# A change to a kernel

A Trainium2 kernel in raw Bass. Each change is traced through the code before it is run; then its result is given, and at the end why.

## The inputs

From the reference program:

~~~python
D_MODEL = 1024
BATCH = 1
SEQ = 512
DEPTH = 1
D_MIX = D_MODEL
D_A = D_MIX // 2
D_B = D_MIX - D_A
HEAD_DIM = 64
N_GROUPS_A = D_A // HEAD_DIM
N_GROUPS_B = D_B // HEAD_DIM
K_SHORT = 3
K_CONFORMER = 31
K_FFN = 3
D_FF = 2816
D_IN = 3 * D_A + 2 * D_B
RMS_EPS = 1e-6
LN_EPS = 1e-5
DEPTH_2 = 2
CHUNK = 64
N_MIXERS = 2
RET_HEADS = 4
RET_DK = D_MODEL // RET_HEADS
RET_DV = 2 * RET_DK
RET_QK = RET_HEADS * RET_DK
RET_VW = RET_HEADS * RET_DV
ROPE_BASE = 10000.0
ATT_HEADS = 16
ATT_DH = D_MODEL // ATT_HEADS
PAST_CHUNKS = 8
BAND_PAST = PAST_CHUNKS * CHUNK
BAND = (PAST_CHUNKS + 1) * CHUNK
MAX_REL = 256
REL_TABLE = MAX_REL + CHUNK
D_FF_2 = 4 * D_MODEL
EPS = 1e-6
_drawn_inputs = setup_inputs
def setup_inputs(seed=0):
    out = dict(first_inputs(seed))
    for name, value in second_inputs(seed + 1).items():
        if name != "x":
            out[name + "_2"] = value
    return out
def setup_inputs(seed=0):
    import zlib
    import numpy as np
    out = dict(_drawn_inputs(seed))
    spreads = {}
    factors = {'ln_b_b': 4.739,
     'ret_gn_g_2': 13.802,
     'att_rel_bias_2': 64.0,
     'mlp_norm_g_2': 4.615,
     'att_w_in_2': 3.485,
     'att_w_out_2': 3.43}
    for name, (base, spread) in spreads.items():
        noise = np.random.default_rng([zlib.crc32(name.encode()), seed]).standard_normal(out[name].shape)
        drawn = base * np.exp(spread * noise) if base else spread * noise
        out[name] = __import__('jax').numpy.asarray(drawn.astype(out[name].dtype))
    for name, factor in factors.items():
        out[name] = (out[name] * factor).astype(out[name].dtype)
    return out
~~~

## The kernel

This version passes the check below. Parts that the changes do not touch are left out, as marked.

~~~python
from contextlib import ExitStack
import concourse.bass as bass
from concourse import mybir
import numpy as np
F32 = mybir.dt.float32
F32R = mybir.dt.float32r
ALU = mybir.AluOpType
ACT = mybir.ActivationFunctionType
P = 128
SEQ = 512
D = 1024
KT = D // P
ST = SEQ // P
# ... lines 14 to 33 left out
                  ("mlp_norm_g_2", 16), ("final_norm_g_2", 8), ("conv_b_w", 124), ("conv_ffn_w", 66)):
    ROWS[_name] = (_at, _n)
    _at += _n
N_ROWS = _at
TENSOR_TAPS = 11
# ... lines 39 to 47 stand in the diff
TURNED = ((4, 0, 512), (5, 512, 512), (6, 1024, 256))
SCORES = {0: (2, 0), 2: (2, 128), 3: (3, 0), 1: (6, 256)}
K4_ORDER = [0, 2, 1, 3, 4, 6, 5, 7]
NATURAL = list(range(KT))
def taps_after(u):
# ... lines 53 to 61 left out
class Counts:
    def __init__(self, engine, sems):
        self.engine = engine
# ... lines 65 to 67 left out
    def made(self, sem, k=1):
        self.of[sem].n += k
        self.latest = sem
        return k
    def next(self, sem, k=1):
        self.of[sem].n += k
        return self.of[sem].value()
    def now(self, sem):
        return self.of[sem].value()
# ... lines 77 to 80 left out
        before = [x.n for x in every]
# ... lines 82 to 92 left out
def build(nc, phases, x_in, w_in, w_out, w_gate, w_up, w_down, ret_w_in, ret_w_out, att_w_in,
# ... lines 94 to 97 left out
    with ctx:
# ... lines 99 to 115 left out
        r_bc = sb("r_bc", [P, SEQ])
        ssq = sb("sum_of_squares", [P, SEQ])
        diag_rows = sb("diagonals", [P, SEQ])
        ident = sb("ident", [P, P])
        ones = sb("ones", [P, P])
        prm = sb("prm", [P, N_ROWS])
        cols = sb("cols", [P, 64])
        with ExitStack() as early:
            work = early.enter_context(nc.sbuf_tensor("work", [P, 8448], F32))
            tap_w = early.enter_context(nc.sbuf_tensor("tap_w", [P, 4, 2, P], F32))
        sb("work_in_attention", [P, 7176])
        ko = sb("k_odd", [P, 4, SEQ], F32R)
        ps = ctx.enter_context(nc.psum_tensor("ps", [P, 8, SEQ], F32))
        bias_dram = nc.dram_tensor("bias_by_query", (ATT_HEADS, P, SEQ), F32).ap()
        bias_rows = nc.dram_tensor("bias_rows", (ATT_HEADS, EXT), F32).ap()
        diag = diag_rows[:, :].rearrange("p (i c) -> p i c", i=ST)
        ms, root, rc, t4 = (cols[:, 4 * k:4 * k + 4] for k in range(4))
# ... lines 133 to 148 left out
        squares = part(5124, 4, SEQ)
# ... lines 150 to 159 left out
        def sem(name):
            sems.append(ctx.enter_context(nc.semaphore(name)))
            return sems[-1]
        w_landed = [sem(f"w_landed{i}") for i in range(2)]
# ... lines 164 to 171 left out
        hi_made = sem("hi_made")
        curve_made = sem("curve_made")
        to_hi = sem("to_hi")
        to_curve = sem("to_curve")
        stats_in = sem("stats_in")
        stats_done = sem("stats_done")
# ... lines 178 to 189 left out
        ext_landed = sem("ext_landed")
        ext_built = sem("ext_built")
        ext_stored = sem("ext_stored")
        bias_spread = sem("bias_spread")
        tab_landed = sem("tab_landed")
# ... lines 195 to 200 stand in the diff
        conv_done = sem("conv_done")
        act_step = sem("act_step")
        k_copied = [sem(f"k_copied{t}") for t in range(2)]
        mix_copied = sem("mix_copied")
        mix_added = sem("mix_added")
        mix_ready = sem("mix_ready")
        turned_before_att = 4 * RET_HEADS if "ret" in phases else 0
        pt_before_att = ST * RET_HEADS if "ret" in phases else 0
# ... lines 209 to 211 left out
        def next_prep(f):
            k = phases.index(f) + 1
            if k == len(phases):
                return ("final", "final_norm_g_2", 0)
# ... lines 216 to 219 left out
        def _(sp):
            c = Counts(sp, sems)
            def load(matrix, k0, nk, c0, width):
                slot = c.block.n % 2
                if c.block.beyond(1):
                    sp.wait_ge(w_lo, 2 * c.block.value(-1))
# ... lines 226 to 228 left out
                src = matrix.rearrange("(k p) f -> p k f", p=P)[:, rows, wide]
                sp.dma_start(dst, src).then_inc(w_landed[slot], c.made(w_landed[slot], 16))
# ... lines 231 to 237 left out
            for f in phases:
                if f == "mix":
                    for j in range(2):
                        load(w_in, 0, KT, 3 * D_A + 256 * j, 256)
                        if j == 0:
                            n = KT // X_LOADS
                            sp.dma_start(x[:, 0:n, :], x_tiles[:, 0:n, :]).then_inc(x_landed[0], 16)
# ... lines 245 to 250 left out
                if f == "ffn":
                    def chunk(i, tiles=8):
                        for b in range(tiles // 2):
                            load(w_gate, 0, KT, i * 1024 + 256 * b, 256)
                            load(w_up, 0, KT, i * 1024 + 256 * b, 256)
# ... lines 256 to 258 left out
                if f == "ret":
                    def head(h):
                        load(ret_w_in, 0, KT, h * 256, 256)
                        load(ret_w_in, 0, KT, h * 256 + 1024, 256)
                        for k0 in (0, 4):
                            load(ret_w_in, k0, 4, h * 512 + 2048, 512)
                        for c0 in (4096, 4352):
                            load(ret_w_in, 0, KT, h * 512 + c0, 256)
                        outs_k4(ret_w_out, h * 4)
                    c.repeat(RET_HEADS, head)
                if f == "att":
                    def group(g):
                        for c0 in (0, 1024, 2048):
                            load(att_w_in, 0, KT, g * 256 + c0, 256)
# ... lines 273 to 277 left out
                    outs_k4(att_w_out, 4)
                if f in ("mlp0", "mlp1"):
                    m = int(f[-1])
                    def chunk(i, m=m):
                        for b in range(4):
                            load(w1[m], 0, KT, i * 1024 + 256 * b, 256)
# ... lines 284 to 291 stand in the diff
        def _(pool):
            c = Counts(pool, sems)
            nc.gpsimd.memset(ones[:, :], 1.0).then_inc(ones_set, 1)
            def pair(i):
                for slot in range(2):
                    for half in range(2):
                        pool.wait_ge(w_hi, c.next(w_hi))
                        cut = (slice(None), slot, slice(None), slice(HALF * half, HALF * (half + 1)))
# ... lines 300 to 305 stand in the diff
            banks = [4]
            def product(o, a, b, first, last):
                nc.tensor.matmul(o, a[0], b[0], start=first, stop=False, skip_group_check=True)
                nc.tensor.matmul(o, a[0], b[1], start=False, stop=False, skip_group_check=True)
                return nc.tensor.matmul(o, a[1], b[0], start=False, stop=last, skip_group_check=True)
            def weights(slot, width):
                return [t[:, slot, :].rearrange("p (k c) -> p k c", c=width) for t in (wh, wl)]
            def unit8(rhs, nk=KT, fresh=None, slot=None, half=None, ahead=1, between=None):
# ... lines 314 to 320 left out
                for k in range(nk):
# ... lines 322 to 324 left out
                    mm = product(ps[:, c.unit.n % banks[0], :], a, [t[:, k, :] for t in rhs], k == 0, k == nk - 1)
                mm.then_inc(unit_done, c.made(unit_done))
                c.unit.n += 1
            def unit4(rhs, k0, ready=None, fresh=False, bank0=None, last=None):
# ... lines 329 to 332 left out
                for m, k in [(m, k) for tiles in ((0, 1, 2), (3,)) for m in range(2) for k in tiles]:
# ... lines 334 to 339 left out
                    bank = (2 * half if bank0 is None else bank0) + m
                    mm = product(ps[:, bank, :], a, [t[:, k0 + k, :] for t in rhs], k == 0, k == 3)
                mm.then_inc(unit_done, c.made(unit_done))
                c.unit.n += 1
            def unit_v(lhs):
# ... lines 345 to 348 left out
                for m in range(2):
                    s = 2 * half + m
                    for k in range(KT):
                        a = [t[:, k, P * s:P * (s + 1)] for t in lhs]
                        mm = product(ps[:, c.unit.n % banks[0], 256 * m:256 * (m + 1)], a, [t[:, k, :] for t in w],
                                     k == 0, k == KT - 1)
                mm.then_inc(unit_done, c.made(unit_done))
                c.unit.n += 1
            def unit_value(n):
# ... lines 358 to 362 left out
                for s in (2 * half, 2 * half + 1):
                    for k in range(4):
                        a = [t[:, n // 2 * 4 + k, P * s:P * (s + 1)] for t in X]
                        mm = product(ps[:, s, :], a, [t[:, k, :] for t in w], n < 2 and k == 0, n >= 2 and k == 3)
                mm.then_inc(unit_done, c.made(unit_done))
                c.unit.n += 1
            def column_sums(src, col=0):
                for i in range(ST):
                    mm = nc.tensor.matmul(ps[:, 4, col + i:col + i + 1], src[:, P * i:P * (i + 1)], ones[:, 0:1],
                                          start=True, stop=True, skip_group_check=True)
                return mm
            def stats(second=None):
                pe.wait_ge(stats_in, c.next(stats_in))
                mm = column_sums(ssq)
# ... lines 377 to 387 stand in the diff
                order = order or list(range(nk))
                late = nk // 2
                for part in (order[:-late], order[-late:]):
                    for n in range(2):
                        if between and n and part[0] != order[0]:
                            between()
                        first = part[0] == order[0]
# ... lines 395 to 401 left out
                        for k in part:
# ... lines 403 to 405 left out
                            mm = product(ps[:, (c.unit.n + n) % banks[0], :], a, [t[:, k, :] for t in rhs],
                                         k == order[0], k == order[-1])
                        if not first:
                            mm.then_inc(unit_done, c.made(unit_done))
                c.unit.n += 2
            def first_units(order, double=False):
                unit_pair(X, order=order, ready=x_ready, fresh=True, between=lambda: stats(r_bc if double else None))
# ... lines 413 to 418 stand in the diff
                    unit8(X)
                    stats()
                    unit8(X, between=spread)
                    for u in range(4, MIX_UNITS):
                        unit8(X)
                        for g in taps_after(u):
# ... lines 425 to 427 left out
                            for m in range(2):
                                mm = nc.tensor.matmul(ps[:, 6 + m, :], tap_w[:, g % 4, m, :], upad[:, 2 + m, g:g + SEQ],
                                                      start=g == 0, stop=g == TENSOR_TAPS - 1, skip_group_check=True)
                            if g == TENSOR_TAPS - 1:
                                mm.then_inc(taps_done, c.made(taps_done))
                    unit4(H, 0, ready=hid_ready, fresh=True)
                    pe.wait_ge(conv_done, c.next(conv_done, 4))
                    for t in range(4):
                        mm = nc.tensor.matmul(ps[:, 5, :], ones[:, :], cacc[:, t, :], start=t == 0, stop=t == 3,
                                              skip_group_check=True)
                    mm.then_inc(stats_done, c.made(stats_done))
                    unit4(H, 0)
                    stats()
                    unit4(H, 0)
                    spread()
                    unit4(H, 0)
                    unit4(H, 4, ready=hid_ready)
                    for _ in range(3):
                        unit4(H, 4)
                    order = K4_ORDER
                if f == "ffn":
# ... lines 449 to 459 left out
                    order = NATURAL
                if f == "ret":
                    def head(h, first=False):
# ... lines 463 to 472 left out
                        for j in range(ST):
                            n = SEQ - P * j
                            for t in range(2):
                                mm = product(ps[:, 4 + j, 0:n], [v[:, t, P * j:P * (j + 1)] for v in (kh, kl)],
                                             [v[:, t, P * j:SEQ] for v in (qh, ql)], t == 0, t == 1)
                            mm.then_inc(scores_done, c.made(scores_done))
# ... lines 479 to 482 left out
                        for i in range(ST):
                            if i >= 2:
                                pe.wait_ge(o_copied, c.next(o_copied))
                            for j in range(i + 1):
                                at = BY_KEY[j] + P * (i - j)
                                mm = product(ps[:, 6 + i % 2, :], [v[:, at:at + P] for v in (pth, ptl)],
                                             [v[:, 4 + j, :] for v in (hh, hl)], j == 0, j == i)
                            mm.then_inc(mixed_done, c.made(mixed_done))
# ... lines 491 to 494 left out
                        for j in range(4):
                            for i in range(ST):
                                mm = nc.tensor.transpose(ps[:, 4 + j, P * i:P * (i + 1)],
                                                         o_sb[:, i, P * j:P * (j + 1)], ident[:, :])
                            mm.then_inc(turned, c.made(turned))
# ... lines 500 to 505 left out
                    order = K4_ORDER
                if f in ("mlp0", "mlp1"):
# ... lines 508 to 517 left out
                    order = NATURAL
                if f == "att":
# ... lines 520 to 525 left out
                    def scores(h):
# ... lines 527 to 532 left out
                        for i in SCORES:
                            bank, at = SCORES[i]
                            n = P * (i + 1)
                            if i == 0 and h:
                                pe.wait_ge(s_taken, ST * h)
# ... lines 538 to 541 left out
                            mm = nc.tensor.matmul(ps[:, bank, at:at + n], q[:, P * i:P * (i + 1)], k_lo[:, 0:n],
                                                  start=False, stop=True, skip_group_check=True)
                            if i != 0:
                                mm.then_inc(scores_done, c.made(scores_done))
                    def turn(h):
                        pe.wait_ge(p_ready, c.next(p_ready))
                        for bank, at, n in TURNED:
                            if bank == SCORES[1][0] and h + 1 < ATT_HEADS:
                                pe.wait_ge(s_taken, ST * (h + 2))
                            for j in range(ST):
                                if not at <= BY_KEY[j] < at + n:
                                    continue
                                for i in range(j, ST):
                                    src = BY_QUERY[i] + P * j
                                    o = BY_KEY[j] - at + P * (i - j)
                                    mm = nc.tensor.transpose(ps[:, bank, o:o + P], probs[:, h % 2, src:src + P], ident[:, :])
                            mm.then_inc(turned, c.made(turned))
                    def mix(h):
# ... lines 560 to 562 left out
                        for j in range(ST):
# ... lines 564 to 567 left out
                            mm = nc.tensor.matmul(ps[:, 7, P * j:SEQ], both, ptl[:, BY_KEY[j]:BY_KEY[j] + n],
                                                  start=False, stop=j == ST - 1, skip_group_check=True)
                        mm.then_inc(mixed_done, c.made(mixed_done))
# ... lines 571 to 582 left out
                    for h in range(1, ATT_HEADS):
                        s, last_group = h % 4, h >= ATT_HEADS - 4
                        if s == 0:
# ... lines 586 to 590 left out
                            continue
# ... lines 592 to 607 left out
                    unit4_narrow(3)
                    mix(ATT_HEADS - 1)
                    banks[0] = 4
                    pe.wait_ge(mix_ready, ATT_HEADS - 2)
                    unit4(H, 4, fresh=True, last=(mix_ready, ATT_HEADS))
# ... lines 613 to 620 stand in the diff
            act.dma_start(prm[:, :], params).then_inc(p_landed, 16)
            for i in range(X_LOADS):
                n = KT // X_LOADS
                if i:
                    act.dma_start(x[:, n * i:n * (i + 1), :], x_tiles[:, n * i:n * (i + 1), :]).then_inc(x_landed[i], 16)
            act.dma_start(ident[:, :], ident_c).then_inc(c_landed, 16)
            act.dma_start(ext[:, 255:575], rel_bias).then_inc(ext_landed, 16)
            def convert(n=1):
                for _ in range(n):
                    place = c.of[w_hi]
                    halves = place.n
                    if place.turn is None and halves >= 2 * n_blocks:
                        return
                    slot, half = halves // 2 % 2, halves % 2
                    act.wait_ge(w_landed[slot], place.value(-(halves % 4)) * 4 + 16)
                    cut = (slice(None), slot, slice(None), slice(HALF * half, HALF * (half + 1)))
                    view = [t[:, :, :].rearrange("p s (k c) -> p s k c", c=256)[cut] for t in (wh, raw)]
                    nc.scalar.activation(view[0], view[1], ACT.Copy).then_inc(w_hi, c.made(w_hi))
# ... lines 639 to 642 left out
            def make_root():
                act.wait_ge(to_curve, c.next(to_curve))
                nc.scalar.activation(root, ms, ACT.Sqrt).then_inc(curve_made, c.made(curve_made))
            def hi_of(dst, src):
                act.wait_ge(to_hi, c.next(to_hi))
                nc.scalar.activation(dst, src, ACT.Copy).then_inc(hi_made, c.made(hi_made))
            def prep(d, place, kind, name, row):
# ... lines 650 to 659 stand in the diff
                nc.scalar.activation(x[:, d, :], x[:, d, :], ACT.Copy, scale=prow("norm_final_g", d)).then_inc(act_step, c.made(act_step))
                act.wait_ge(act_step, c.now(act_step))
                nc.scalar.activation(xh[:, d, :], x[:, d, :], ACT.Copy, scale=prow(name, row + d)).then_inc(hi_made, c.made(hi_made))
                nc.scalar.activation(squares[:, 2 * (place % 2) + 1, :], x[:, d, :], ACT.Square).then_inc(curve_made, c.made(curve_made))
            def out_units8(prepare=None):
                for d in range(KT):
                    if prepare:
                        prep(d, d, *prepare)
                    after_unit()
            def out_units4(prepare=None):
                for n, d in enumerate(K4_ORDER):
                    if prepare:
                        prep(d, n, *prepare)
# ... lines 673 to 676 left out
            def value_hi(dst, c0):
                act.wait_ge(unit_done, c.unit.value(1))
                u, half = c.unit.n, c.unit.n % 2
                for m in range(2):
                    s = 2 * half + m
                    last = nc.scalar.activation(dst[:, s, c0:c0 + 256], ps[:, u % banks[0], 256 * m:256 * (m + 1)],
                                                ACT.Copy, scale=rc[:, s:s + 1])
                last.then_inc(hi_made, c.made(hi_made))
# ... lines 685 to 691 left out
            act.wait_ge(ones_set, 1)
            nc.scalar.activation(cols[:, 0:1], ones[:, 0:1], ACT.Copy).then_inc(act_step, c.made(act_step))
# ... lines 694 to 696 left out
            for d in range(KT):
                act.wait_ge(x_landed[d * X_LOADS // KT], 16)
                nc.scalar.activation(xh[:, d, :], x[:, d, :], ACT.Copy, scale=prow("norm_mix_g", d)).then_inc(
# ... lines 700 to 704 left out
                for k in SQUARES_AFTER.get(d, ()):
                    nc.scalar.activation(x_squares[:, k, :], x[:, k, :], ACT.Square).then_inc(curve_made, c.made(curve_made))
            act.wait_ge(ext_built, 1)
            act.dma_start(bias_rows, ext[:, :]).then_inc(ext_stored, 16)
            for f in phases:
                nxt = next_prep(f)
                if f == "mix":
                    make_root()
                    for u in range(MIX_UNITS):
# ... lines 714 to 719 left out
                        if u in (3, 7):
                            for t in range(2):
                                act.wait_ge(unit_taken, c.unit.value(t - 1))
                                nc.scalar.activation(gbuf[:, t, :], gbuf[:, t, :], ACT.Sigmoid).then_inc(curve_made, c.made(curve_made))
                        if u >= 16:
                            act.wait_ge(unit_taken, c.unit.value())
                            nc.scalar.activation(hh[:, u - 16, :], ybuf[:, u % 2, :], ACT.Copy).then_inc(hi_made, c.made(hi_made))
                    after_unit()
                    for t in range(4):
                        act.wait_ge(to_curve, c.next(to_curve))
                        nc.scalar.activation(ln_squares[t], cacc[:, t, :], ACT.Square).then_inc(curve_made, c.made(curve_made))
# ... lines 731 to 733 left out
                    for t in range(4):
# ... lines 735 to 738 left out
                        nc.scalar.activation(hh[:, 4 + t, :], cacc[:, t, :], ACT.Copy).then_inc(hi_made, c.made(hi_made))
                    after_unit()
                    out_units4(nxt)
                if f == "ffn":
                    for dst, src in ((cos, cos_c), (sin, sin_c), (decay, decay_c)) if "ret" in phases else ():
                        act.dma_start(dst, src).then_inc(tab_landed, 16)
                    def chunk(i, tiles=8, prepare=None, first=False, spreads=False):
                        for b in range(tiles // 2):
# ... lines 747 to 750 left out
                            for t in range(2):
# ... lines 752 to 754 left out
                                nc.scalar.activation(gact[:, t, :], gconv[:, t, :], ACT.Silu).then_inc(curve_made, c.made(curve_made))
# ... lines 756 to 830 left out
                if f == "att":
# ... lines 832 to 837 left out
                    def qk_hi(n, later=0):
# ... lines 839 to 841 left out
                        nc.scalar.activation(odd[64:P, n // 2, :], hval[64:P, n % 2, :], ACT.Copy).then_inc(hi_made, c.made(hi_made))
# ... lines 843 to 850 left out
                    def v_unit(n):
# ... lines 852 to 856 left out
                        last.then_inc(hi_made, c.made(hi_made))
# ... lines 858 to 860 left out
                    def exps(h):
# ... lines 862 to 866 left out
                        last.then_inc(curve_made, c.made(curve_made))
                        if h + 4 < ATT_HEADS:
                            load_bias(h + 4)
                    def probs_hi():
                        for bank, at, n in TURNED:
                            act.wait_ge(turned, c.next(turned))
                            nc.scalar.activation(pth[:, at:at + n], ps[:, bank, 0:n], ACT.Copy).then_inc(hi_made, c.made(hi_made))
                    def mixed_copy(h):
# ... lines 875 to 877 left out
                        nc.scalar.activation(mixed[h % 2][64:P, :], ps[64:P, 7, :], ACT.Copy).then_inc(mix_copied, 1)
                    def mixed_hi(h):
                        rows = slice(64 * (h % 2), 64 * (h % 2) + 64)
                        act.wait_ge(mix_added, h + 1)
                        nc.scalar.activation(hh[rows, h // 2, :], mixed[h % 2][rows, :], ACT.Copy).then_inc(hi_made, c.made(hi_made))
# ... lines 883 to 899 left out
                    for h in range(1, ATT_HEADS):
                        s, last_group = h % 4, h >= ATT_HEADS - 4
                        if s == 0:
# ... lines 903 to 909 left out
                            continue
# ... lines 911 to 923 left out
                        probs_hi()
                        mixed_hi(h - 1)
                    after_unit()
                    mixed_copy(ATT_HEADS - 1)
                    mixed_hi(ATT_HEADS - 1)
# ... lines 929 to 934 stand in the diff
            V = nc.vector
            banks = [4]
            def bank():
                return ps[:, c.unit.n % banks[0], :]
            def refine(signal=dve_step):
                dve.wait_ge(curve_made, c.next(curve_made))
                V.reciprocal(rc, root).then_inc(dve_step, c.made(dve_step))
                dve.wait_ge(dve_step, c.now(dve_step))
                V.tensor_tensor(t4, rc, rc, ALU.mult).then_inc(dve_step, c.made(dve_step))
                dve.wait_ge(dve_step, c.now(dve_step))
                V.tensor_tensor(t4, t4, ms, ALU.mult).then_inc(dve_step, c.made(dve_step))
                dve.wait_ge(dve_step, c.now(dve_step))
                V.tensor_scalar(t4, t4, -0.5, 1.5, ALU.mult, ALU.add).then_inc(dve_step, c.made(dve_step))
                dve.wait_ge(dve_step, c.now(dve_step))
                V.tensor_tensor(rc, rc, t4, ALU.mult).then_inc(signal, c.made(signal))
# ... lines 950 to 966 stand in the diff
                dve.wait_ge(dve_step, c.now(dve_step))
            def input_lo(d, name, row):
                dve.wait_ge(hi_made, c.next(hi_made))
                V.scalar_tensor_tensor(xl[:, d, :], x[:, d, :], prow(name, row + d), xh[:, d, :].bitcast(F32),
                                       ALU.mult, ALU.subtract).then_inc(x_ready, c.made(x_ready))
            def start_sums(prepare, signal):
                if prepare[0] == "double":
                    V.memset(r_bc[:, :], 0.0).then_inc(dve_step, c.made(dve_step))
                V.memset(ssq[:, :], 0.0).then_inc(signal, c.made(signal))
            def next_input(d, place, prepare, signal, last):
                kind, name, row = prepare
                def add_squares(total, which, signal):
                    dve.wait_ge(curve_made, c.next(curve_made))
                    dve.wait_ge(*c.own())
                    V.tensor_tensor(total[:, :], total[:, :], squares[:, 2 * (place % 2) + which, :], ALU.add).then_inc(
                        signal, c.made(signal))
                if kind == "double":
                    add_squares(ssq, 0, signal)
                    input_lo(d, name, row)
                    add_squares(r_bc, 1, stats_in if last else dve_step)
                else:
                    add_squares(ssq, 0, stats_in if last else signal)
                    if kind == "norm":
                        input_lo(d, name, row)
            def finish_tile(order, n, prepare, signal):
# ... lines 992 to 999 stand in the diff
                    dve.wait_ge(unit_done, c.next(unit_done))
                    signal = x_added if prepare else unit_taken
                    V.tensor_tensor(x[:, d, :], x[:, d, :], bank(), ALU.add).then_inc(signal, c.made(signal))
                    if prepare:
                        finish_tile(NATURAL, d, prepare, unit_taken)
                    c.unit.n += 1
            def out_units4(prepare=None, between=None):
                for n, d in enumerate(K4_ORDER):
# ... lines 1008 to 1011 left out
                    signal = x_added if prepare else ends
                    V.tensor_tensor(x[:, d, :], x[:, d, :], ps[:, 2 * half + m, :], ALU.add).then_inc(signal, c.made(signal))
                    if prepare:
                        finish_tile(K4_ORDER, n, prepare, ends)
# ... lines 1016 to 1019 left out
            def scaled(dst, name=unit_taken, scale=None):
                dve.wait_ge(unit_done, c.next(unit_done))
                if scale is None:
                    i = V.tensor_tensor(dst, bank(), r_bc[:, :], ALU.mult)
                else:
                    i = V.scalar_tensor_tensor(dst, bank(), scale, r_bc[:, :], ALU.mult, ALU.mult)
                i.then_inc(name, c.made(name))
                c.unit.n += 1
            def hid_lo(k, src):
                dve.wait_ge(hi_made, c.next(hi_made))
                V.tensor_tensor(hl[:, k, :], src, hh[:, k, :].bitcast(F32), ALU.subtract).then_inc(hid_ready, c.made(hid_ready))
            dve.wait_ge(p_landed, 16)
            for d in range(KT):
                dve.wait_ge(x_landed[d * X_LOADS // KT], 16)
                input_lo(d, "norm_mix_g", 0)
                for k in ADDS_AFTER.get(d, ()):
                    dve.wait_ge(curve_made, c.next(curve_made, 2 if k == 1 else 1))
                    dve.wait_ge(*c.own())
                    so_far = x_squares[:, 0, :] if k == 1 else ssq[:, :]
                    signal = stats_in if k == KT - 1 else dve_step
                    V.tensor_tensor(ssq[:, :], so_far, x_squares[:, k, :], ALU.add).then_inc(signal, c.made(signal))
# ... lines 1041 to 1049 left out
            for f in phases:
                nxt = next_prep(f)
                if f == "mix":
                    factor()
                    conv_at = list(FIRST_TAP)
                    def conv(pair, taps):
                        for _ in range(taps):
                            for t in (2 * pair, 2 * pair + 1):
# ... lines 1058 to 1063 left out
                                src, w = upad[:, t, k:k + SEQ], prow("conv_b_w", 4 * k + t)
                                acc, total = ps[:, CONV_BANK[t], :], cacc[:, t, :]
                                if first:
                                    if t >= 2:
                                        dve.wait_ge(conv_done, c.now(conv_done))
                                    V.tensor_scalar(acc, src, w, prow("conv_b_b", t), ALU.mult, ALU.add).then_inc(
                                        dve_step, c.made(dve_step))
                                    continue
                                signal = conv_done if last and t < 2 else dve_step
                                V.scalar_tensor_tensor(total if last else acc, src, w, acc, ALU.mult, ALU.add).then_inc(
                                    signal, c.made(signal))
                                if last and t >= 2:
                                    if t == 2:
                                        dve.wait_ge(taps_done, c.next(taps_done))
                                    dve.wait_ge(dve_step, c.now(dve_step))
# ... lines 1079 to 1082 left out
                    for j in range(2):
# ... lines 1084 to 1091 left out
                        for t in range(2):
                            dve.wait_ge(curve_made, c.next(curve_made))
                            u = upad[:, 2 * j + t, PADC:PADC + SEQ]
                            signal = u_ready if (j, t) == (1, 1) else dve_step
                            V.tensor_tensor(u, u, gbuf[:, t, :], ALU.mult).then_inc(signal, c.made(signal))
                            dve.wait_ge(signal, c.now(signal))
                        if j:
                            V.tensor_tensor(r_sq, r_bc[:, :], r_bc[:, :], ALU.mult).then_inc(dve_step, c.made(dve_step))
# ... lines 1100 to 1138 left out
                    def layer_norm(n):
                        if n == 0:
# ... lines 1141 to 1147 left out
                            for t in (2, 3):
                                dve.wait_ge(dve_step, c.now(dve_step))
                                dve.wait_ge(curve_made, c.next(curve_made))
                                signal = stats_in if t == 3 else dve_step
# ... lines 1152 to 1335 left out
                if f == "att":
                    banks[0] = 2
                    factor()
                    def value_lo():
# ... lines 1340 to 1342 left out
                        for m in range(2):
                            s = 2 * half + m
                            signal = unit_taken if m else dve_step
                            each = bank()[:, 256 * m:256 * (m + 1)].rearrange("p (h d) -> p h d", h=4)
                            V.scalar_tensor_tensor(av_part(s, 1), each, rc[:, s:s + 1], av_part(s, 0).bitcast(F32),
                                                   ALU.mult, ALU.subtract).then_inc(signal, c.made(signal))
# ... lines 1349 to 1351 left out
                    def qk_lo(n):
                        dve.wait_ge(hi_made, c.next(hi_made))
                        dve.wait_ge(unit_taken, c.now(unit_taken))
# ... lines 1355 to 1359 left out
                        for rows, lo, hi in pairs:
                            signal = qk_ready if rows is high else dve_step
                            V.tensor_tensor(lo, hval[rows, n % 2, :], hi.bitcast(F32), ALU.subtract).then_inc(signal, c.made(signal))
# ... lines 1363 to 1374 left out
                    def normalise(h):
                        dve.wait_ge(curve_made, c.next(curve_made))
                        V.reciprocal(rinv, rs).then_inc(dve_step, c.made(dve_step))
                        dve.wait_ge(dve_step, c.now(dve_step))
                        for i in range(ST):
                            cut = slice(BY_QUERY[i], BY_QUERY[i] + P * (i + 1))
                            signal = p_ready if i == ST - 1 else dve_step
                            V.tensor_scalar(probs[:, h % 2, cut], probs[:, h % 2, cut], rinv[:, i:i + 1], None, ALU.mult).then_inc(signal, c.made(signal))
                    def probs_lo():
                        for bk, at, n in TURNED:
                            dve.wait_ge(hi_made, c.next(hi_made))
# ... lines 1386 to 1391 left out
                    def mixed_lo(h):
                        rows = slice(64 * (h % 2), 64 * (h % 2) + 64)
                        dve.wait_ge(hi_made, c.next(hi_made))
# ... lines 1395 to 1397 left out
                    def out_narrow(n):
                        dve.wait_ge(unit_done, c.next(unit_done))
                        for m in range(2):
                            d = K4_ORDER[2 * n + m]
                            signal = unit_taken if m else dve_step
                            V.tensor_tensor(x[:, d, :], x[:, d, :], ps[:, m, :], ALU.add).then_inc(signal, c.made(signal))
# ... lines 1404 to 1416 left out
                    for h in range(1, ATT_HEADS):
                        s, last_group = h % 4, h >= ATT_HEADS - 4
                        if s == 0:
# ... lines 1420 to 1427 left out
                            continue
# ... lines 1429 to 1442 left out
                        probs_lo()
                        mixed_lo(h - 1)
                    out_narrow(3)
                    mixed_add(ATT_HEADS - 1)
                    mixed_lo(ATT_HEADS - 1)
# ... lines 1448 to 1455 stand in the diff
           "att_rel_bias_2", "att_w_out_2", "mlp_w1_2", "mlp_w2_2"]
def constants():
    half = D // RET_HEADS // 2
    f = np.float32
    inv = np.exp(-np.log(f(10000.0)) * np.arange(half, dtype=f) / f(half)).astype(f)
# ... lines 1461 to 1465 left out
    return {"ident": np.eye(P, dtype=f), "cos": np.cos(angle).astype(f), "sin": np.sin(angle).astype(f),
# ... lines 1467 to 1492 left out
~~~

## The check

Each version is built for the chip and then run in the instruction-level simulator with its race detector on. The run must end, and the outputs must be finite and agree with the reference within bounds. A version can fail by a data race, a semaphore race, a deadlock, NaN or inf, wrong values, a read of memory that it has not written, or a refusal by the build. The simulator fills memory that was never written with NaN and refuses most reads of bytes that still belong to an earlier tile.

## Change 1, to the kernel above

~~~diff
--- before.py
+++ after.py
@@ -39,9 +39,11 @@
 FIRST_TAP_UNIT = 9
 FIRST_TAP = [0, 0, TENSOR_TAPS, TENSOR_TAPS]
 SQUARES_AFTER = {1: (0,), 3: (1, 2), 5: (3, 4), 7: (5, 6, 7)}
-ADDS_AFTER = {3: (1,), 5: (2,), 7: (3, 4, 5, 6, 7)}
+ADDS_AFTER = {7: (1, 2, 3, 4, 5, 6, 7)}
 CONV_BANK = [5, 4, 5, 4]
 X_LOADS = 4
+WARM_FIRST, WARM_LAST = 9, 4
+OUT_BY_POOL = (3, 5)
 BY_KEY = [0, 640, 1024, 512]
 BY_QUERY = [0, 1024, 128, 512]
 PACKED = 1280
@@ -195,6 +197,10 @@
         out_ready = sem("out_ready")
         out_stored = sem("out_stored")
         ones_set = sem("ones_set")
+        r_copied = sem("r_copied")
+        r_spread = sem("r_spread")
+        last_square = sem("last_square")
+        pool_ready = sem("pool_ready")
         u_ready = sem("u_ready")
         taps_made = sem("taps_made")
         taps_done = sem("taps_done")
@@ -284,8 +290,12 @@
                         outs_k8(w2[m], i * 8)
                     c.repeat(MLP_CHUNKS, chunk)
             assert c.block.n == n_blocks
+            by_dve = [n for n in range(KT) if n not in OUT_BY_POOL]
             for n in range(KT):
-                sp.wait_ge(out_ready, n + 1)
+                if n in OUT_BY_POOL:
+                    sp.wait_ge(pool_ready, OUT_BY_POOL.index(n) + 1)
+                else:
+                    sp.wait_ge(out_ready, by_dve.index(n) + 1)
                 sp.dma_start(out[P * n:P * (n + 1), :], x[:, n, :]).then_inc(out_stored, 16)
             sp.wait_ge(out_stored, 16 * KT)
         @block.gpsimd
@@ -300,6 +310,9 @@
                         view = [t[:, :, :].rearrange("p s (k c) -> p s k c", c=256)[cut] for t in (wl, raw, wh)]
                         nc.gpsimd.tensor_tensor(view[0], view[1], view[2].bitcast(F32), ALU.subtract).then_inc(w_lo, c.made(w_lo))
             c.repeat(n_blocks // 2, pair)
+            pool.wait_ge(r_copied, 1)
+            for n in OUT_BY_POOL:
+                nc.gpsimd.tensor_tensor(x[:, n, :], x[:, n, :], r_bc[:, :], ALU.mult).then_inc(pool_ready, 1)
         @block.tensor
         def _(pe):
             c = Counts(pe, sems)
@@ -377,11 +390,25 @@
                 if second is not None:
                     mm = column_sums(second, 4)
                 mm.then_inc(stats_done, c.made(stats_done))
-            def spread():
+            def spread(parts=1, signal=stats_done, bank=5):
+                for i in range(ST):
+                    if parts and i % (ST // parts) == 0:
+                        pe.wait_ge(stats_in, c.next(stats_in))
+                    mm = nc.tensor.matmul(ps[:, bank, P * i:P * (i + 1)], ones[:, :], diag[:, i, :],
+                                          start=True, stop=True, skip_group_check=True)
+                mm.then_inc(signal, c.made(signal))
+            def keep_warm(n):
+                for _ in range(n):
+                    nc.tensor.matmul(ps[:, 7, 0:P], ones[:, :], ones[:, :], start=True, stop=True, skip_group_check=True)
+            def last_stats():
                 pe.wait_ge(stats_in, c.next(stats_in))
-                for i in range(ST):
-                    mm = nc.tensor.matmul(ps[:, 5, P * i:P * (i + 1)], ones[:, :], diag[:, i, :],
-                                          start=True, stop=True, skip_group_check=True)
+                for which in range(2):
+                    if which:
+                        pe.wait_ge(last_square, 1)
+                    src = squares[:, 2 * ((KT - 1) % 2), :] if which else ssq
+                    for i in range(ST):
+                        mm = nc.tensor.matmul(ps[:, 4, i:i + 1], src[:, P * i:P * (i + 1)], ones[:, 0:1],
+                                              start=which == 0 and i == 0, stop=which == 1, skip_group_check=True)
                 mm.then_inc(stats_done, c.made(stats_done))
             X, H = (xh, xl), (hh, hl)
             def unit_pair(rhs, nk=KT, order=None, ready=None, fresh=False, across=False, between=None):
@@ -413,6 +440,9 @@
                 unit8(X, between=spread)
                 unit8(X)
             order = NATURAL
+            pe.wait_ge(ones_set, 1)
+            pe.wait_ge(w_landed[0], 16)
+            keep_warm(WARM_FIRST)
             for f in phases:
                 if f == "mix":
                     unit_pair(X, order=order, ready=x_ready, fresh=True)
@@ -613,8 +643,10 @@
                     for _ in range(3):
                         unit4(H, 4)
                     order = K4_ORDER
-            stats()
-            spread()
+            last_stats()
+            keep_warm(WARM_LAST)
+            spread(ST, r_spread)
+            spread(0, r_spread, 6)
         @block.scalar
         def _(act):
             c = Counts(act, sems)
@@ -650,10 +682,11 @@
                 act.wait_ge(x_added, c.next(x_added))
                 if kind == "norm":
                     nc.scalar.activation(xh[:, d, :], x[:, d, :], ACT.Copy, scale=prow(name, row + d)).then_inc(hi_made, c.made(hi_made))
-                nc.scalar.activation(squares[:, 2 * (place % 2), :], x[:, d, :], ACT.Square).then_inc(curve_made, c.made(curve_made))
+                signal = last_square if kind == "final" and place == KT - 1 else curve_made
+                nc.scalar.activation(squares[:, 2 * (place % 2), :], x[:, d, :], ACT.Square).then_inc(signal, c.made(signal))
                 if kind == "norm":
                     return
-                act.wait_ge(curve_made, c.now(curve_made))
+                act.wait_ge(signal, c.now(signal))
                 if kind == "final":
                     nc.scalar.activation(x[:, d, :], x[:, d, :], ACT.Copy, scale=prow(name, row + d)).then_inc(hi_made, c.made(hi_made))
                     return
@@ -929,6 +962,9 @@
                     banks[0] = 4
                     out_units4(nxt)
             make_root()
+            act.wait_ge(hi_made, c.now(hi_made))
+            act.wait_ge(r_spread, 2)
+            nc.scalar.activation(r_bc[:, :], ps[:, 6, :], ACT.Copy).then_inc(r_copied, 1)
         @block.vector
         def _(dve):
             c = Counts(dve, sems)
@@ -950,17 +986,23 @@
                 dve.wait_ge(signal, c.now(signal))
             def mean_square(n, eps):
                 V.tensor_scalar(ms, ps[:, 4, 0:ST], 1.0 / n, eps, ALU.mult, ALU.add).then_inc(to_curve, c.made(to_curve))
-            def diagonals(col, spread=True):
+            def diagonals(col, spread=True, parts=1):
+                if parts > 1:
+                    for i in range(ST):
+                        V.tensor_scalar(diag[:, i, :], ident[:, :], col[:, i:i + 1], None, ALU.mult).then_inc(
+                            stats_in, c.made(stats_in))
+                    dve.wait_ge(r_spread, 1)
+                    return
                 each = bass.AP(ident[:, :].tensor, ident[:, :].offset, [ident[:, :].ap[0], [0, ST], [1, P]])
                 of = bass.AP(col.tensor, col.offset, [col.ap[0], [1, ST], [0, P]])
                 V.tensor_tensor(diag, each, of, ALU.mult).then_inc(stats_in, c.made(stats_in))
                 if spread:
                     dve.wait_ge(stats_done, c.next(stats_done))
-            def spread_factor():
+            def spread_factor(parts=1):
                 dve.wait_ge(stats_done, c.next(stats_done))
                 mean_square(D, EPS)
                 refine()
-                diagonals(rc)
+                diagonals(rc, parts=parts)
             def factor():
                 spread_factor()
                 V.tensor_copy(r_bc[:, :], ps[:, 5, :]).then_inc(dve_step, c.made(dve_step))
@@ -992,8 +1034,8 @@
                 if n == 0:
                     start_sums(prepare, signal)
                 else:
-                    next_input(order[n - 1], n - 1, prepare, signal, False)
-                if n == KT - 1:
+                    next_input(order[n - 1], n - 1, prepare, signal, prepare[0] == "final" and n == KT - 1)
+                if n == KT - 1 and prepare[0] != "final":
                     next_input(order[n], n, prepare, dve_step, True)
             def out_units8(prepare=None):
                 for d in range(KT):
@@ -1448,8 +1490,10 @@
                     banks[0] = 4
                     out_units4(nxt)
             dve.wait_ge(hi_made, c.next(hi_made, KT))
-            spread_factor()
+            spread_factor(ST)
             for n in range(KT):
+                if n in OUT_BY_POOL:
+                    continue
                 V.tensor_tensor(x[:, n, :], x[:, n, :], ps[:, 5, :], ALU.mult).then_inc(out_ready, 1)
 PHASES = ["mix", "ffn", "ret", "mlp0", "att", "mlp1"]
 WEIGHTS = ["w_in", "w_out", "w_gate", "w_up", "w_down", "ret_w_in_2", "ret_w_out_2", "att_w_in_2",
~~~

### Trace

1. Hunks in order.
- Constants: `ADDS_AFTER` moves all ssq additions behind tile 7; `WARM_FIRST`, `WARM_LAST`, `OUT_BY_POOL = (3, 5)` appear.
- Four semaphores: r_copied, r_spread, last_square, pool_ready.
- SP: output stores wait on pool_ready for tiles 3 and 5, on out_ready otherwise.
- Pool: after its loop, multiplies x tiles 3 and 5 by r_bc.
- PE: `spread` gains parts, signal, bank; `keep_warm` writes bank 7; `last_stats` writes bank 4.
- PE start: waits on ones_set and w_landed[0], nine warm matmuls.
- PE end: last_stats, four warm matmuls, spread into bank 5, then bank 6.
- ACT prep: the final tile's square signals last_square.
- ACT end: copies bank 6 to r_bc.
- DVE: `diagonals` in four parts; `finish_tile` drops the eighth addition in the final norm; the final loop skips tiles 3 and 5.

2. `ADDS_AFTER`. Does the curve_made count still match? ACT produces squares 0; 1,2; 3,4; 5,6,7: eight increments. DVE at d = 7 takes `2 if k == 1 else 1`, then one each for k = 2..7: eight. k = 1 writes ssq from x_squares[0] and [1]; later steps read ssq after `dve.wait_ge(*c.own())`, which is dve_step. k = 7 signals stats_in once, as before. The slots are distinct, and no printed ACT wait in the input loop needs an earlier addition. Closed.

3. PE start. ones is read after `pe.wait_ge(ones_set, 1)`, which the Pool memset raises. `pe.wait_ge(w_landed[0], 16)`: can a second DMA supply part of the 16? Block 2, the next in slot 0, waits for w_lo to reach 2, and w_lo follows w_hi, which follows ACT's wait for 16 on the same semaphore. So the first 16 belongs wholly to block 0, and the wait depends on nothing PE produces: SP's first load has no wait (`beyond(1)`). No cycle.

4. Bank 7 at the start. Its next printed user is the tap matmul, `ps[:, 6 + m, :]` with m = 1, start at g = 0. That is PE again, and the Trainium skill's PSUM page says matmuls start and complete in program order. The convolution accumulators of DVE lie in banks 4 and 5. The nine results are read by nobody. Closed.

5. Old callers of `spread`: parts = 1 gives `i % 4 == 0`, true only at i = 0, so one stats_in wait, bank 5, stats_done. Same as before. parts = 0 in the last call short-circuits before `ST // parts`, so no division by zero.

6. The final tile path. DVE at n = 0 clears ssq; n = 1..7 calls `next_input(order[n - 1], n - 1, ...)`, adding squares of places 0..6. At n = 7 the last flag is True, so stats_in is signalled. Place 7 is skipped. curve_made: ACT gives seven for places 0..6 and last_square for place 7; DVE takes seven. Then make_root gives one and refine takes one. Balanced.

7. At n = 7 the signal `unit_taken` is replaced by stats_in, so unit_taken ends one short. Does anything need it? It frees a bank for a later unit, and after mlp1 the printed PE code is last_stats, keep_warm and the two spreads, none of which waits on it. ACT's end waits on to_curve, hi_made and r_spread only. The body of after_unit is left out; ACT's prep pace comes from x_added in the printed line. Nothing printed hangs.

8. ACT prep at place 7: the square goes to squares slot `2 * (7 % 2)` = 2; `act.wait_ge(signal, c.now(signal))` now uses last_square, so the in-place gain multiplication of x still follows the square's read. PE's src is `squares[:, 2 * ((KT - 1) % 2), :]`, slot 2 as well, after `pe.wait_ge(last_square, 1)`. Slot 2 has no later writer. The place 5 content was consumed by DVE before the tile 7 residual addition in its queue, as already arranged.

9. `last_stats` flags. i = 0, which = 0 has start: by the Trainium skill's PSUM page this clears the written bits of all of bank 4 in the quadrants written, here all four. i = 1..3 with start False find clear bits and overwrite columns 1..3. which = 1 finds set bits in columns 0..3 and adds. So bank 4 holds the sum of eight squares; stale data in columns 1..3 is not added. Had every i started the bank, column 0 would have lost its bit; it does not. stats_done is raised once, and spread_factor waits once before reading.

10. Diagonals. Four tensor_scalar writes raise stats_in four times; `spread(ST, r_spread)` waits with i % 1 == 0, four times. Each PE wait covers its own slice, which was written under that increment. rc is ready: refine ends with a wait on its signal. The parts path returns without a stats_done wait, and PE raises r_spread instead, so neither side is left over. Overwriting diag is safe against the old spread, because DVE waited for the earlier stats_done. tensor_scalar with a [P,1] fp32 operand is legal on VectorE.

11. Banks 5, 6, 7 at the end. DVE reads bank 5 after r_spread 1 while PE writes bank 6: different banks, so no collision. Does ACT read bank 6 early? It waits for r_spread 2, raised on the last matmul into 6. Bank 6 and bank 7 were last used by attention: the last mix needs all pth and ptl parts, and `last=(mix_ready, ATT_HEADS)` follows mixed_copy and mixed_add, so those reads ended before PE continued. The mlp bodies are partly left out; printed unit code with `banks[0] = 4` uses banks 0..3, so no reader of 6 or 7 appears there.

12. r_bc. ACT overwrites it; the latest earlier readers are DVE's operations in mlp1. They precede stats_in in DVE's queue, and their unit_taken increments gate bank reuse by PE, so r_spread 2 lies after them. The "final" kind does not use r_bc for sums. New readers are Pool only, after `pool.wait_ge(r_copied, 1)`.

13. x tiles 3 and 5 on Pool. ACT's gain write must have landed: `act.wait_ge(hi_made, c.now(hi_made))` comes before the copy that raises r_copied, so Pool is ordered behind it. Both inputs and the output are SBUF, as the PSUM page requires for GpSimd, and this is why bank 6 is copied out first. DVE skips the same two tiles. Each Pool core works on its own partitions, and the two tiles do not feed each other.

14. Stores. by_dve = [0, 1, 2, 4, 6, 7], six out_ready increments; tile 7 waits for 6. Tile 3 waits pool_ready 1, tile 5 waits 2. All are produced without any dependence on SP's output stores. No cycle: PE needs DVE, DVE needs hi_made from ACT, ACT needs x_added and later to_curve, Pool comes last.

15. Weighing. No printed line gives a fault. The riskiest new access is Pool's in-place product on x[3] and x[5], closed by `act.wait_ge(hi_made, c.now(hi_made))` before r_copied; next is the accumulation in bank 4, closed by the single start. What remains uncertain is the left-out mlp and after_unit code. The forecast is a pass.

Verdict before the run: it passes the check (chance of passing: 88 in 100).

### Result

The version passed the check. It also gave the right result on a Trainium2 chip.

## Why change 1 passed

A near version failed with a data race:

~~~text
PsumBankConflict: PSUM bank conflict (core 0): Activation READ(ps) and the earlier DVE READ(ps) both use PSUM bank 5, partitions 0-31, and nothing orders them: the earlier instruction is DVE instruction #1471 and engine Activation is only synchronized with DVE instructions through #1465.
Prior Instruction I-13990 : DVE TensorTensor out=[dt.float32@x_set+3584:[[4096, 128], [1, 512]]] in=[dt.float32@x_set+3584:[[4096, 128], [1, 512]], dt.float32@ps_set+2560:[[4096, 128], [1, 512]]] op=AluOpType.mult  update:S[out_ready]++1
[cut]
~~~

From that version to this one:

~~~diff
--- before.py
+++ after.py
@@ -391,9 +391,9 @@
                     mm = column_sums(second, 4)
                 mm.then_inc(stats_done, c.made(stats_done))
-            def spread(parts=1, signal=stats_done):
+            def spread(parts=1, signal=stats_done, bank=5):
                 for i in range(ST):
-                    if i % (ST // parts) == 0:
+                    if parts and i % (ST // parts) == 0:
                         pe.wait_ge(stats_in, c.next(stats_in))
-                    mm = nc.tensor.matmul(ps[:, 5, P * i:P * (i + 1)], ones[:, :], diag[:, i, :],
+                    mm = nc.tensor.matmul(ps[:, bank, P * i:P * (i + 1)], ones[:, :], diag[:, i, :],
                                           start=True, stop=True, skip_group_check=True)
                 mm.then_inc(signal, c.made(signal))
@@ -647,4 +647,5 @@
             keep_warm(WARM_LAST)
             spread(ST, r_spread)
+            spread(0, r_spread, 6)
         @block.scalar
         def _(act):
@@ -963,6 +964,6 @@
             make_root()
             act.wait_ge(hi_made, c.now(hi_made))
-            act.wait_ge(r_spread, 1)
-            nc.scalar.activation(r_bc[:, :], ps[:, 5, :], ACT.Copy).then_inc(r_copied, 1)
+            act.wait_ge(r_spread, 2)
+            nc.scalar.activation(r_bc[:, :], ps[:, 6, :], ACT.Copy).then_inc(r_copied, 1)
         @block.vector
         def _(dve):
~~~

The easiest place to break is the shared final factor. After `spread(ST, r_spread)`, DVE multiplies six x tiles by `ps[:, 5, :]` while ACT copies the same factor into `r_bc` for Pool. Nothing orders those two readers.

The near version had one `spread(ST, r_spread)`, and ACT read `ps[:, 5, :]` after `r_spread` reached 1, the value that DVE also waits for. The message names the DVE product that signals `out_ready`: offset 2560 is 5 × 512, so bank 5, and 3584 is 7 × 512, so x tile 7. ACT was synchronized with DVE only through #1465, and the product is #1471. The text of the matching Activation read is cut, but the `r_bc` copy is the only ACT read of `ps` that the diff above changes, and the conflict is gone once it reads bank 6. The rule comes from the message, and the Trainium skill's PSUM page agrees: two engines collide in one bank and quadrant, reads against reads included.

Here `spread(0, r_spread, 6)` writes a second copy to bank 6. It takes no further `stats_in`, since `if parts and` skips the wait. ACT waits `act.wait_ge(r_spread, 2)` and reads `ps[:, 6, :]`; DVE keeps bank 5 from `r_spread` 1. PE writes bank 6 while DVE may read bank 5, which are different banks. GpSimd cannot read PSUM, hence the copy through ACT.

The trace in hindsight. The forecast was right. Step 11 decided it, keeping DVE on bank 5 and ACT on bank 6; step 5 settled that the second `spread` takes no wait. Step 15 ranked the Pool product on tiles 3 and 5 as the riskiest access, whereas the near run shows the bank split was the tender point; step 11 did cover it. Steps 7 and 11 rested partly on left-out code: the body of `after_unit` and the mlp parts. The pass settles for the simulated run that `unit_taken`, one short, blocks nothing and that no race was found on banks 6 and 7. The chip run gave the right result.

To carry over. When a change gives a second engine a read of a PSUM result that another engine already reads, check whether the two reads are ordered or lie in different banks; two unordered reads of one bank and quadrant are already a conflict.
